# A change to a kernel

A Trainium2 kernel in Tile. Each change is traced through the code before it is run; then its result is given, and at the end why.

## The inputs

From the reference program:

~~~python
D_MODEL = 1024
BATCH = 1
SEQ = 512
DEPTH = 1
GRID_W = 64
CTX_LEN = 256
HEAD_DIM = 64
A_HEADS = 8
A_KV_HEADS = 2
A_GROUP = A_HEADS // A_KV_HEADS
A_WIDTH = A_HEADS * HEAD_DIM
B_HEADS = 4
B_V_DIM = 2 * HEAD_DIM
B_WIDTH = B_HEADS * B_V_DIM
N_BRANCH = 2
A_Q_COLS = A_HEADS * HEAD_DIM
A_KV_COLS = A_KV_HEADS * HEAD_DIM
B_QK_COLS = B_HEADS * 2 * HEAD_DIM
IN_SPLIT = [A_Q_COLS, A_KV_COLS, A_KV_COLS, B_QK_COLS, B_QK_COLS, B_WIDTH, D_MODEL, D_MODEL]
IN_COLS = sum(IN_SPLIT)
IN_OFFSETS = [int(v) for v in np.cumsum(IN_SPLIT)[:-1]]
ROPE_THETA = 10000.0
AXIS_PAIRS = HEAD_DIM // 4
Q_BLOCK = 128
N_EXPERTS = 32
TOP_K = 4
D_EXPERT = D_MODEL
SWIGLU_LIMIT = 7.0
SWIGLU_ALPHA = 1.702
MOE_BLOCK = 128
N_MOD = 6
EPS = 1e-6
SUBLN_EPS = 1e-5
kernel_name = "hybrid_gqa_diffattn_moe_dit_block"
~~~

The reference program's inputs, by name, type and shape:

~~~text
x: float32 [1, 512, 1024]
c: float32 [1, 1024]
ctx: float32 [1, 256, 1024]
c_ctx: float32 [1024]
w_ada: float32 [1, 1024, 6144]
b_ada: float32 [1, 6144]
norm_attn: float32 [1, 1024]
w_in: float32 [1, 1024, 4352]
q_norm_a: float32 [1, 64]
k_norm_a: float32 [1, 64]
q_norm_b: float32 [1, 64]
k_norm_b: float32 [1, 64]
lambda_q1: float32 [1, 64]
lambda_k1: float32 [1, 64]
lambda_q2: float32 [1, 64]
lambda_k2: float32 [1, 64]
subln_b: float32 [1, 128]
w_oa: float32 [1, 512, 1024]
w_ob: float32 [1, 512, 1024]
w_out: float32 [1, 1024, 1024]
norm_mlp: float32 [1, 1024]
router_w: float32 [1, 1024, 32]
router_b: float32 [1, 32]
w_gate: float32 [1, 32, 1024, 1024]
b_gate: float32 [1, 32, 1024]
w_up: float32 [1, 32, 1024, 1024]
b_up: float32 [1, 32, 1024]
w_down: float32 [1, 32, 1024, 1024]
b_down: float32 [1, 32, 1024]
~~~

## The kernel

This version passes the check below. Parts that the changes do not touch are left out, as marked.

~~~python
import math
from contextlib import ExitStack
import concourse.bass as bass
import concourse.tile as tile
from concourse import mybir
from concourse._compat import with_exitstack
FT = mybir.dt.float32
FR = mybir.dt.float32r
BF = mybir.dt.bfloat16
I32 = mybir.dt.int32
AF = mybir.ActivationFunctionType
OP = mybir.AluOpType
AX = mybir.AxisListType.X
PSUM = bass.MemoryType.PSUM
DRAM = bass.MemoryType.DRAM
T, TC, D, E = 512, 256, 1024, 32
NK = D // 128
# ... lines 18 to 22 left out
FIXED, SMALL, SLOTS = 1, 16, 64
# ... lines 24 to 30 left out
):
    nc = tc.nc
    PE, ACT, DVE, POOL, SP = nc.tensor, nc.scalar, nc.vector, nc.gpsimd, nc.sync
# ... lines 34 to 38 left out
    const = ctx.enter_context(tc.tile_pool(name="const", bufs=1))
    def open_pool(name, side=None, space=None, stack=None):
        s = stack if stack is not None else ctx
# ... lines 42 to 47 left out
    def mm(o, l, r, start, stop):
        PE.matmul(o, l, r, start=start, stop=stop)
    def rep(ap, n):
        return ap[:, None, :].to_broadcast([ap.shape[0], n, ap.shape[1]])
    def col(ap, n):
        return ap[:, :, None].to_broadcast([ap.shape[0], ap.shape[1], n])
    marks = const.tile([128, 2, 128], FT, name="marks")
    SP.dma_start(marks, marks_in.rearrange("p (a q) -> p a q", a=2))
    ident = marks[:, 0]
    identr = const.tile([128, 128], FR, name="identr")
    DVE.tensor_copy(identr, ident)
    before = const.tile([128, 128], BF, name="before")
    DVE.tensor_copy(before, marks[:, 1])
    ones_b = const.tile([128, 128], BF, name="ones_b")
    DVE.memset(ones_b, 1.0)
# ... lines 63 to 65 left out
    POOL.iota(iota_e, pattern=[[1, E]], base=0, channel_multiplier=0, allow_small_or_imprecise_dtypes=True)
    slots1 = const.tile([128, 128], FT, name="slots1")
    POOL.iota(slots1, pattern=[[1, 128]], base=1, channel_multiplier=0, allow_small_or_imprecise_dtypes=True)
    slots2 = const.tile([128, 128], FT, name="slots2")
    POOL.iota(slots2, pattern=[[0, 2], [1, 64]], base=1, channel_multiplier=0, allow_small_or_imprecise_dtypes=True)
# ... lines 71 to 73 left out
    aux = const.tile([128, 2, 4, E], FT, name="aux")
    rkm = const.tile([128, 4, E], FT, name="rkm")
    cap = const.tile([128, E], FT, name="cap")
    def tokens_of(a):
        POOL.iota(a[:, 0], pattern=[[128, 4], [0, E]], base=-T, channel_multiplier=1,
                  allow_small_or_imprecise_dtypes=True)
    tokens_of(aux)
# ... lines 81 to 85 left out
    gv = open_pool("gv", "left", stack=gst)
    wst = ExitStack()
    wp = open_pool("wp", "left", stack=wst)
    acc2 = gv.tile([128, 2, D], FT, name="acc")
    acc = [acc2[:, j] for j in range(2)]
    gm_bc = gv.tile([128, D], FT, name="gm")
    right = ExitStack()
    base = open_pool("base", "right", stack=right)
    gA = [base.tile([128, 4, T], FT, name=f"g{j}") for j in range(2)]
    yA = base.tile([128, 4, T], FT, name="y")
    rsq = base.tile([128, 4, 16], FT, name="rsq")
    gsub = base.tile([128, 1], FT, name="gsub")
    nlam = base.tile([128, 1], FT, name="nlam")
    cp = open_pool("cp", "right", stack=right)
    cTH = cp.tile([128, NK, TC], FR, name="cH")
    cTL = cp.tile([128, NK, TC], FR, name="cL")
    hst = ExitStack()
    hp = open_pool("hp", "right", stack=hst)
    hTH = hp.tile([128, NK, T], FR, name="hTH")
# ... lines 105 to 113 left out
    def widen(stack):
        wide.append(open_pool("wp2", "left", stack=stack))
# ... lines 116 to 122 left out
    def load_raw(ap, a, b):
        raw = block("wraw", a, b, FT, 2)
        SP.dma_start(raw, ap)
        return raw
    def split_w(raw, sub=None, at=None):
        a, b = raw.shape[1], raw.shape[2]
        if at is None:
            h, l = block("wh", a, b, FR, 3), block("wl", a, b, FR, 3)
        else:
            h, l = at[:, 0], at[:, 1]
        ACT.copy(h, raw)
        (sub or DVE).tensor_sub(l, raw, h)
# ... lines 135 to 137 left out
    def rsqrt(pool, v, y, n, bufs=2):
        t = pool.tile([128, n], FT, name=f"rs_t{n}", bufs=bufs)
        DVE.tensor_scalar(y.bitcast(I32), v.bitcast(I32), 1, None, op0=OP.logical_shift_right)
# ... lines 141 to 148 left out
    ps = open_pool("ps0", space=PSUM, stack=pst)
# ... lines 150 to 154 left out
    PE.transpose(p_cols[:, :41], cr, ident[:41, :41])
# ... lines 156 to 161 left out
    DVE.tensor_scalar(s2, s2, 0.5, 0.5, op0=OP.mult, op1=OP.add)
# ... lines 163 to 167 left out
    DVE.reduce_sum(fold, ident.rearrange("p (j m) -> p m j", m=32)[:, 0:2], axis=AX)
    ms = sp.tile([128, 8], FT, name="ms")
    rr = sp.tile([128, 8], FT, name="rr")
    def normalized(src, nt, o, junk):
        v, r = ms[:, o:o + nt], rr[:, o:o + nt]
        for i in range(nt):
            ACT.activation(junk, src[:, i], AF.Square, scale=1.0 / 32.0, accum_out=v[:, i:i + 1])
        DVE.tensor_scalar(v, v, EPS, None, op0=OP.add)
        rsqrt(sp, v, r, nt)
        for i in range(nt):
            DVE.tensor_scalar(src[:, i], src[:, i], r[:, i:i + 1], None, op0=OP.mult)
    def channels(ps, src, nt, k, dst, bufs):
        p = ps.tile([128, 4, 128], FT, name="ptr", bufs=bufs)
        for i in range(nt):
            PE.transpose(p[:, i], src[:, i, k * 128:(k + 1) * 128], ident)
        ACT.copy(dst, p[:, :nt].rearrange("p i t -> p (i t)"))
    def tables():
        chans = sp.tile([128, 8, HD], FT, name="h32", bufs=2)
        SP.dma_start(chans, chans_in.to_broadcast([128, 8 * HD]).rearrange("p (j d) -> p j d", d=HD))
# ... lines 187 to 193 left out
        DVE.reduce_sum(le, lp, axis=AX)
        ACT.activation(le, le, AF.Exp)
        DVE.tensor_sub(nlam, le[:, 1:2], le[:, 0:1])
        DVE.tensor_scalar(nlam, nlam, LAM_INIT, None, op0=OP.subtract)
        for j in range(4):
            POOL.tensor_mul(rope[j][:, 0], rt[:, 0], rep(gains[:, j], 4))
            g2 = gains[:, j].rearrange("p (d two) -> p d two", two=2)
            s4 = rt[:, 1].rearrange("p i (d two) -> p i d two", two=2)
            o2 = rope[j][:, 1].rearrange("p i (d two) -> p i d two", two=2)
            for a in range(2):
                POOL.tensor_mul(o2[:, :, :, a], s4[:, :, :, a], rep(g2[:, :, 1 - a], 4))
# ... lines 205 to 207 left out
    def columns(hf):
        for n in (2 * hf, 2 * hf + 1):
            row = xin[:, n % 2, 0:512] if hf else hraw[6 + n]
            (ACT.copy if n % 2 else DVE.tensor_copy)(row, p_mod[:, n])
            for j in range(4 * n, 4 * n + 4):
                mm(p_mc[:, j], row[:, (j % 4) * 128:(j % 4 + 1) * 128], fold, True, True)
        js = slice(8 * hf, 8 * hf + 8)
        DVE.tensor_add(md[:, js], p_mc[:, js], col(cols[:, 24 + 8 * hf:32 + 8 * hf], 2))
    for hf in range(2):
        raws = []
        for k in range(NK):
            w = w_ada[k * 128:(k + 1) * 128, hf * D:(hf + 1) * D].rearrange("p (o d) -> p o d", o=1)
            if k % 2 == 0:
                raw = sp.tile([128, 1, D], FT, name="araw", bufs=4)
                SP.dma_start(raw, w)
            else:
                raw = load_raw(w, 1, D)
            raws.append(raw)
            if k % 2:
                for n in range(2):
                    for b in (k - 1, k):
                        rows_ = slice(32 * (b % 4), 32 * (b % 4) + 32)
                        PE.matmul(p_mod[rows_, 2 * hf + n], sil32[:, b], raws[b][:, 0, n * 512:(n + 1) * 512],
                                  start=b < 4, stop=b >= 4, skip_group_check=True)
# ... lines 232 to 254 left out
    def modulated(raw, k, w, H, L):
        n = raw.shape[1]
        h = sp.tile([128, 512], FT, name="h32", bufs=2)
        ACT.activation(H, raw, AF.Identity, bias=Bc[:, k, w:w + 1], scale=Ac[:, k, w:w + 1])
        POOL.tensor_scalar(h[:, :n], raw, Ac[:, k, w:w + 1], Bc[:, k, w:w + 1], op0=OP.mult, op1=OP.add)
        DVE.tensor_sub(L(), h[:, :n], H)
    hTL = []
    def low(k):
        hTL.append(hp.tile([128, T], FR, name=f"l{k}"))
# ... lines 264 to 268 left out
    def product3(p, h, l, wh, wl, first, last):
        mm(p, h, wh, first, False)
        mm(p, h, wl, False, False)
        mm(p, l, wh, False, last)
    def product3g(p, wh, wl, h, l, first, last):
        mm(p, wh, h, first, False)
        mm(p, wl, h, False, False)
        mm(p, wh, l, False, last)
    late = []
    def flush(n=0):
        while len(late) > n:
# ... lines 280 to 288 left out
    def project(ps, ws, width, tiles, done, each, lag=1, then=None):
        out = None
        for i in tiles:
# ... lines 292 to 295 left out
            late.append(done(i, p))
# ... lines 297 to 299 left out
    def qk_post(pp, p, nh, j, i, is_q, bufs=2):
        n = nh * HD
        src = p[:, :n]
        sq = pp.tile([128, 512], FT, name="sq", bufs=bufs)
        ACT.activation(sq[:, :n], src, AF.Square, scale=0.125)
        v = pp.tile([128, nh], FT, name=f"v{nh}", bufs=2)
        DVE.reduce_sum(v, sq[:, :n].rearrange("p (h d) -> p h d", d=HD), axis=AX)
        DVE.tensor_scalar(v, v, EPS, None, op0=OP.add)
        r = pp.tile([128, nh], FT, name=f"y{nh}", bufs=2)
        rsqrt(pp, v, r, nh)
        s3 = src.rearrange("p (h d) -> p h d", d=HD)
# ... lines 311 to 322 left out
        S = rope[j][:, 1, i].rearrange("p (d two) -> p d two", two=2)
# ... lines 324 to 328 left out
    def split2(dst, src, sub):
        ACT.copy(dst[:, :, 0], src)
        sub.tensor_sub(dst[:, :, 1], src, dst[:, :, 0])
    def heads_transposed(ps, src, dst, i):
        for hh in range(2):
            pt = ps.tile([128, 4, 128], FR, name="ptr", bufs=2)
            for h in range(4):
                PE.transpose(pt[:, h], src[:, 4 * hh + h].rearrange("p a d -> p (a d)"), identr)
            ACT.copy(dst[:, 4 * hh:4 * hh + 4, i * 128:(i + 1) * 128], pt)
    pj = ExitStack()
    ps = open_pool("psA", space=PSUM, stack=pj)
    p_kva, pks = [], []
    for _ in range(3):
        pk = ps.tile([128, 2, 256], FT, name="pk", bufs=3)
        mm(pk.rearrange("p i c -> p (i c)"), before[:, 0:1].to_broadcast([128, 128]),
           ones_b[:, 0:1].to_broadcast([128, 512]), True, False)
        p_kva += [pk[:, 0], pk[:, 1]]
        pks.append(pk)
    w_kva = []
    for kc in range(4):
        w_kva.append(split_w(raw_kva[kc], at=sp.tile([128, 2, 2, 256], FR, name="araw", bufs=4)))
# ... lines 350 to 365 left out
    QTA = [base.tile([128, 4, T], FR, name=f"g{2 + j}") for j in range(2)]
    KHA = ap_.tile([128, 2, T + TC], FR, name="KHA")
    KLA = ap_.tile([128, 2, T + TC], FR, name="KLA")
    VAs = ap_.tile([128, 6, 2, 128], FR, name="VAs")
    pp = open_pool("pp", "right", stack=pj)
    def qa_done(i, p):
        o = qk_post(pp, p, 8, 0, i, True)
        q2 = pp.tile([128, 8, 2, HD], FR, name="q2", bufs=2)
        split2(q2, o, DVE)
        def pe():
            for hh in range(2):
                pt = ps.tile([128, 4, 128], FR, name="ptr", bufs=2)
                for h in range(4):
                    PE.transpose(pt[:, h], q2[:, 4 * hh + h].rearrange("p a d -> p (a d)"), identr)
                ACT.copy(QTA[hh][:, :, i * 128:(i + 1) * 128], pt)
        return pe
    def kva_done(t):
# ... lines 383 to 385 left out
        sq = pp.tile([128, 2, 2, HD], FT, name="sq", bufs=2, padded_shape=[128, 2, 4, HD])
# ... lines 387 to 390 left out
        DVE.reduce_sum(v, sq, axis=AX)
        v = v.rearrange("p i h -> p (i h)")
        DVE.tensor_scalar(v, v, EPS, None, op0=OP.add)
        r = pp.tile([128, 2, 2], FT, name="y4", bufs=2)
        rsqrt(pp, v, r.rearrange("p i h -> p (i h)"), 4)
        o = pp.tile([128, 2, 2, HD], FT, name="qr", bufs=2, padded_shape=[128, 2, 4, HD])
        DVE.tensor_mul(o, s4, r[:, :, :, None].to_broadcast([128, 2, 2, HD]))
        if t == 2:
            DVE.tensor_mul(o, o, gains[:, None, 1:2].to_broadcast([128, 2, 2, HD]))
        else:
            halves = [a.rearrange("p i h (d two) -> p i h d two", two=2) for a in (sq, o)]
            S = rope[1][:, 1, i:i + 2].rearrange("p i (d two) -> p i d two", two=2)
            for a in range(2):
                DVE.tensor_mul(halves[0][:, :, :, :, a], halves[1][:, :, :, :, 1 - a],
                               S[:, :, None, :, a].to_broadcast([128, 2, 2, HD // 2]))
            DVE.tensor_mul(o, o, rope[1][:, 0, i:i + 2, None, :].to_broadcast([128, 2, 2, HD]))
            DVE.tensor_add(o, o, sq)
        k2s = []
        for b in range(2):
            o4 = o[:, b, :, None, :].to_broadcast([128, 2, 2, HD])
            k2 = pp.tile([128, 2, 2, 2, HD], FR, name="k2", bufs=4)
            ACT.copy(k2[:, 0], o4)
            POOL.tensor_sub(k2[:, 1], o4, k2[:, 0])
            k2s.append(k2)
        def pe(b):
            pt = ps.tile([128, 2, 2, 128], FR, name="ptr", bufs=2)
            for hl in range(2):
                for h in range(2):
                    PE.transpose(pt[:, hl, h], k2s[b][:, hl, h].rearrange("p a d -> p (a d)"), identr)
            ts = slice((i + b) * 128, (i + b + 1) * 128)
            ACT.copy(KHA[:, :, ts], pt[:, 0])
            ACT.copy(KLA[:, :, ts], pt[:, 1])
# ... lines 423 to 425 left out
    for i in range(4):
# ... lines 427 to 431 left out
        late.append(qa_done(i, p))
# ... lines 433 to 451 left out
    fill = gates(lambda m: ps.tile([128, T], FT, name="pp", bufs=3) if m <= 1 else ps.tile([128, T], FT, name="pg", bufs=1),
# ... lines 453 to 458 left out
    ps = open_pool("psB", space=PSUM, stack=at)
    def scores(ps, tp, q_of, kh, kl, rs, P, sm):
        S = ps.tile([128, 768], FT, name="S", bufs=2, padded_shape=[128, 1024])
        for n0, n1 in ((0, 512), (512, 768)):
            mm(S[:, n0:n1], q_of[0], kh[:, n0:n1], True, False)
            mm(S[:, n0:n1], q_of[1], kl[:, n0:n1], False, True)
        mx = tp.tile([128, 1], FT, name="mx", bufs=4)
        DVE.reduce_max(mx, S, axis=AX)
# ... lines 467 to 469 left out
    def p_transposed(ps, Ps, kp):
        pt = ps.tile([128, 2, 256], FT, name="pt", bufs=2)
        for a in range(2):
            for qi in range(2):
                kt = 2 * kp + a
                PE.transpose(pt[:, a, qi * 128:(qi + 1) * 128], Ps[qi][:, kt * 128:(kt + 1) * 128], ident)
        return pt
    class UnitA:
        def __init__(self, qp, h):
            self.qp, self.h, self.kv, self.P, self.t = qp, h, h // 4, [], []
        def scores(self, qi):
            i, h = self.qp * 2 + qi, self.h
            P = tp.tile([128, 768], FT, name="P", bufs=6)
# ... lines 483 to 488 left out
            self.P.append(P)
        def transpose(self, kp):
            pt = p_transposed(ps, self.P, kp)
            H = tp.tile([128, 2, 256], FR, name="ptH", bufs=3)
            L = tp.tile([128, 2, 256], FR, name="ptL", bufs=3)
            ACT.copy(H, pt)
            DVE.tensor_sub(L, pt, H)
            self.t.append((H, L))
        def values(self, kp):
            if kp == 0:
                self.yp = ps.tile([128, 256], FT, name="yp", bufs=1, padded_shape=[128, 512])
            H, L = self.t[kp]
            for a in range(2):
                kt = 2 * kp + a
                mm(self.yp, VAs[:, kt, self.kv], H[:, a], kt == 0, False)
                mm(self.yp, VAs[:, kt, self.kv], L[:, a], False, kt == 5)
# ... lines 505 to 511 left out
    for n_unit, u in enumerate([UnitA(qp, h) for qp in range(2) for h in range(8)] + [None]):
# ... lines 513 to 540 left out
    KTB = bp.tile([128, 8, T + TC], FR, name="KTB")
# ... lines 542 to 545 left out
    ps = open_pool("psD", space=PSUM, stack=pj)
    def kb_done(i, p):
        o = qk_post(pp, p, 8, 3, i, False)
        k2 = pp.tile([128, 8, 2, HD], FR, name="q2", bufs=2)
# ... lines 550 to 561 left out
    def ada_rest(a, j, k):
        raw = load_raw(w_ada[k * 128:(k + 1) * 128, (2 + j) * D:(3 + j) * D].rearrange("p (o d) -> p o d", o=1), 1, D)
        DVE.scalar_tensor_tensor(a, raw[:, 0], sil[:, k, 0:1], a, op0=OP.mult, op1=OP.add)
    def ada_end(p, a, scale):
        for n in range(2):
            ns = slice(n * 512, (n + 1) * 512)
            mm(p[:, ns], ones_f, a[:, ns], True, True)
            ACT.activation(a[:, ns], p[:, ns], AF.Copy, scale=scale)
    ada_begin(acc[0], 0)
    ada_begin(acc[1], 1)
    ada_begin(gm_bc, 3)
    ada_todo = [(a, j, k) for k in range(NK) for a, j in ((acc[0], 0), (acc[1], 1), (gm_bc, 3))]
# ... lines 574 to 578 left out
    QBt = cp.tile([128, 4, 512], FT, name="cH")
# ... lines 580 to 582 left out
    gB = [base.tile([128, 4, T], FT, name=f"g{2 + j}") for j in range(2)]
    fill = gates(lambda m: ps.tile([128, T], FT, name="pg", bufs=1) if m > 1 else ps.tile([128, T], FT, name="pp", bufs=6),
# ... lines 585 to 606 left out
    ps = open_pool("psE", space=PSUM, stack=pe_)
# ... lines 608 to 610 left out
    yB = cp.tile([128, 4, T], FT, name="cL")
    def queries(u):
        h, i0 = u.h, 2 * u.qp
        q4 = QBt[:, i0:i0 + 2, h * 128:(h + 1) * 128].rearrange("p i (m d) -> p m i d", m=2)
        qds = [tp.tile([128, 2, 2, 2, HD], FR, name=f"qd{hl}", bufs=1) for hl in range(2)]
        for m in range(2):
            q_dup = q4[:, m, :, None, :].to_broadcast([128, 2, 2, HD])
            ACT.copy(qds[0][:, m], q_dup)
            POOL.tensor_sub(qds[1][:, m], q_dup, qds[0][:, m])
        def pe():
            u.q = []
            for hl in range(2):
                QT = tp.tile([128, 2, 256], FR, name=f"qt{hl}", bufs=2)
                pq = ps.tile([128, 4, 128], FR, name="pt", bufs=2)
                for j in range(4):
                    PE.transpose(pq[:, j], qds[hl][:, j // 2, j % 2].rearrange("p a d -> p (a d)"), identr)
                ACT.copy(QT.rearrange("p m t -> p (m t)"), pq.rearrange("p i t -> p (i t)"))
                u.q.append(QT)
        return pe
    class UnitB:
        def __init__(self, h, qp):
            self.h, self.qp, self.P, self.t, self.pm = h, qp, [], [], []
        def scores(self, qi, m):
            i, h = self.qp * 2 + qi, self.h
            P = tp.tile([128, 768], FT, name="P", bufs=4)
# ... lines 636 to 643 left out
            self.pm.append(P)
            if m:
# ... lines 646 to 649 left out
                self.P.append(self.pm[0])
        def transpose(self, kp):
            pt = p_transposed(ps, self.P, kp)
            F = tp.tile([128, 2, 256], FT, name="ptF", bufs=2)
            ACT.copy(F, pt)
            self.t.append(F)
        def values(self, kp):
            for a in range(2):
                kt = 2 * kp + a
                mm(yp, VBt[:, kt, self.h * 128:(self.h + 1) * 128], self.t[kp][:, a], kt == 0, kt == 5)
        def end(self):
# ... lines 661 to 664 left out
            def pe():
                for qi in range(2):
                    i = qp * 2 + qi
                    mm(pv[:, 4 * h + i:4 * h + i + 1], sq[:, qi * 128:(qi + 1) * 128], ones_f[:, 0:1], True, True)
                if qp:
                    subln(h)
            late.append(pe)
    def subln(h):
# ... lines 673 to 678 left out
        def pe():
            p = ps.tile([128, T], FT, name="pt", bufs=2)
            for i in range(4):
                mm(p[:, i * 128:(i + 1) * 128], t[:, i:i + 1].to_broadcast([128, 128]), ident, True, True)
            DVE.scalar_tensor_tensor(yB[:, h], yB[:, h], gsub, p, op0=OP.mult, op1=OP.mult)
        late.append(pe)
    def merge_a(m, p):
        g = gA[m // 4][:, m % 4]
        DVE.scalar_tensor_tensor(g, g, 1.0, p, op0=OP.add, op1=OP.mult)
    yst = ExitStack()
    opened = {}
    def halves(name, src, sub):
        H, L = (opened["yp"].tile([128, 4, T], FR, name=name + c) for c in "HL")
        for k in range(4):
            ACT.copy(H[:, k], src[:, k])
            sub.tensor_sub(L[:, k], src[:, k], H[:, k])
        return H, L
    def filler(gate):
        yield from gate
# ... lines 698 to 700 left out
        acc.append(ac.tile([128, D], FT, name="ac"))
        ada_begin(acc[2], 2)
        yield from out_products(lambda m: ps.tile([128, T], FT, name="pg", bufs=1), w_oa, *halves("yA", yA, DVE),
# ... lines 704 to 708 left out
    for j, u in enumerate(units + [None]):
# ... lines 710 to 744 left out
    for k in range(NK):
        ada_rest(acc[2], 2, k)
# ... lines 747 to 750 left out
    for a, scale in ((acc[0], 0.5), (acc[1], 1.0)):
        ada_end(ps.tile([128, D], FT, name="S", bufs=2), a, scale)
    mTH, mTL = [], []
    def merge_b(m, p):
        a, b = gA[m // 4][:, m % 4], gB[m // 4][:, m % 4]
        DVE.scalar_tensor_tensor(b, b, 1.0, p, op0=OP.add, op1=OP.mult)
        DVE.tensor_add(b, b, a)
        if m % 4 == 3:
            j = m // 4
            h = base.tile([128, 4, T], FR, name=f"g{j}")
            l = base.tile([128, 4, T], FR, name="g2") if j else cp.tile([128, 4, T], FR, name="cH")
            for k in range(4):
                ACT.copy(h[:, k], gB[j][:, k])
                DVE.tensor_sub(l[:, k], gB[j][:, k], h[:, k])
            mTH.append(h)
            mTL.append(l)
    for _ in out_products(lambda m: ps.tile([128, 768], FT, name="S", bufs=2, padded_shape=[128, 1024])[:, :T],
                          w_ob, yBH, yBL, merge_b, DVE):
        pass
    yst.close()
    pe_.close()
    ex, f1 = ExitStack(), ExitStack()
    rp = open_pool("rp", "right", stack=right)
    fp = open_pool("fp", "right", stack=f1)
    ps = open_pool("psM", space=PSUM, stack=ex)
    braw = fp.tile([96, D], FT, name="hT", bufs=2)
    for j, b in enumerate((b_gate, b_up, b_down)):
        POOL.dma_start(braw[32 * j:32 * j + 32], b[0])
    x1s = [rp.tile([128, 2, D], FT, name=f"x1{j}") for j in range(2)]
    x1 = [x1s[i // 2][:, i % 2] for i in range(4)]
# ... lines 781 to 787 stand in the diff
    rb = fp.tile([128, E], FT, name="rb")
    POOL.dma_start(rb, router_b.to_broadcast([128, E]))
    bias = rp.tile([128, 2, D], FR, name="bias")
    DVE.memset(bias[64:128, 1].bitcast(FT), 0.0)
    sel = rp.tile([128, 2, E], FR, name="sel")
    DVE.memset(sel.bitcast(FT), 0.0)
    for j in range(0, 128, 32):
        DVE.tensor_copy(sel[j:j + 32, j // 64], identr[j:j + 32, j:j + 32])
    auxs = rp.tile([128, 4, E, 4], FR, name="auxs")
    DVE.memset(auxs.bitcast(FT), 0.0)
    DVE.tensor_copy(auxs[:, :, :, 0], aux[:, 0])
    rkms = rp.tile([128, 4, E], FT, name="rkms")
    perm = rp.tile([128, E], I32, name="perm")
    ties = rp.tile([128, E], FT, name="ties")
    POOL.iota(ties, pattern=[[-1, E]], base=E - 1, channel_multiplier=0, allow_small_or_imprecise_dtypes=True)
    for e in range(FIXED):
        POOL.memset(ties[:, e:e + 1], -1e5 * (e + 1))
    groups = rp.tile([128, 4], FT, name="groups")
    POOL.memset(groups, 0.0)
    for g in range(4):
        POOL.memset(groups[32 * g:32 * g + 32, g:g + 1], 1.0)
    diag = rp.tile([128, E], FT, name="diag")
    for g in range(4):
        DVE.tensor_copy(diag[32 * g:32 * g + 32], marks[32 * g:32 * g + 32, 0, 32 * g:32 * g + 32])
    xg = []
    for b, n in enumerate((D, 512)):
        t = rp.tile([128, n], FT, name=f"xg{b}")
        POOL.memset(t, 0.0)
        xg.append(t)
# ... lines 817 to 819 left out
            DVE.tensor_scalar(b, b, 1.0, None, op0=OP.add)
        o = 64 * (j % 2)
        ACT.copy(bias[o:o + 32, j // 2], b)
        DVE.tensor_sub(bias[o + 32:o + 64, j // 2], b, bias[o:o + 32, j // 2])
    rws = fp.tile([128, NK, E], FT, name="rws")
    mods = fp.tile([128, 2, NK], FT, name="mods")
    h2s, hTs = {}, {}
    def router_weights():
        pc = ps.tile([128, D], FT, name="py", bufs=1)[:, 0:2 * NK].rearrange("p (a k) -> p a k", a=2)
        for a, v in enumerate((sc_bc, sh_bc)):
            for k in range(NK):
                PE.transpose(pc[:, a, k:k + 1], v[0:1, k * 128:(k + 1) * 128], ident[:1, :1])
        DVE.tensor_copy(mods, pc)
        pb = ps.tile([128, D], FT, name="py", bufs=1)[:, 512:512 + E]
        for k in range(NK):
            mm(pb, mods[:, 1, k:k + 1].to_broadcast([128, 128]), rw[:, k], k == 0, k == NK - 1)
        DVE.tensor_add(rb, rb, pb)
        DVE.tensor_mul(rws, rw, col(mods[:, 0], E))
    def channels_x1(i, n):
        if n == 0:
            hTs[i] = fp.tile([128, NK, 128], FT, name="hT", bufs=2)
        pt = ps.tile([128, NK, 128], FT, name="pt", bufs=1)
        for k in range(4 * n, 4 * n + 4):
            PE.transpose(pt[:, k], x1[i][:, k * 128:(k + 1) * 128], ident)
# ... lines 844 to 850 stand in the diff
        xi, h2, hT = x1[i], h2s[i], hTs[i]
        ms = fp.tile([128, 1], FT, name="ms2", bufs=2)
        r = fp.tile([128, 1], FT, name="r1", bufs=2)
        DVE.scalar_tensor_tensor(ms, sqs[:, i, 0:1], EPS, sqs[:, i, 1:2], op0=OP.add, op1=OP.add)
        rsqrt(fp, ms, r, 1)
        DVE.scalar_tensor_tensor(h2, h2, r, sh_bc, op0=OP.mult, op1=OP.add)
        (ACT if i == 3 else POOL).dma_start(h2d[i * 128:(i + 1) * 128], h2)
        POOL.dma_start(out2[i * 128:(i + 1) * 128], xi)
        lg = fp.tile([128, E], FT, name="lg", bufs=2)
        mk = fp.tile([128, E], FT, name="mk", bufs=2)
        m8 = fp.tile([128, 8], FT, name="m8", bufs=2)
        def transposes():
            channels_x1(i, 1)
        def logits():
            py = ps.tile([128, D], FT, name="py", bufs=1)
            pl = py[:, 0:E]
            for k in range(NK):
                mm(pl, hT[:, k], rws[:, k], k == 0, k == NK - 1)
            DVE.scalar_tensor_tensor(lg, pl, r, rb, op0=OP.mult, op1=OP.add)
            DVE.max(m8, lg)
            gt = fp.tile([128, E], FT, name="gt", bufs=2)
            eq = fp.tile([128, E], FT, name="eq", bufs=2)
            need = fp.tile([128, 1], FT, name="need", bufs=2)
            DVE.tensor_scalar(gt, lg, m8[:, 3:4], None, op0=OP.is_gt)
            DVE.tensor_scalar(eq, lg, m8[:, 3:4], None, op0=OP.is_equal)
            DVE.reduce_sum(need, gt, axis=AX)
            DVE.tensor_scalar(need, need, -1.0, 4.0, op0=OP.mult, op1=OP.add)
            sc = fp.tile([128, E], FT, name="scn", bufs=2)
# ... lines 879 to 882 left out
            masks.append(mkb)
            DVE.tensor_add(mk, gt, eq)
        def ranks():
            pr = ps.tile([128, D], FT, name="py", bufs=1)[:, 512:512 + E]
            mm(pr, before, masks[i], True, i == 0)
            for j in range(i):
                mm(pr, ones_b, masks[j], False, j == i - 1)
            nv = fp.tile([128, 1], FT, name="nv", bufs=2)
            DVE.tensor_scalar(nv, m8[:, 0:1], -1.0, None, op0=OP.mult)
            ex = fp.tile([128, E], FT, name="ex", bufs=2)
            ACT.activation(ex, lg, AF.Exp, bias=nv)
            DVE.tensor_mul(ex, ex, mk)
            sm = fp.tile([128, 1], FT, name="sme", bufs=2)
            DVE.reduce_sum(sm, ex, axis=AX)
            DVE.reciprocal(sm, sm)
            DVE.tensor_scalar(aux[:, 1, i], ex, sm, None, op0=OP.mult)
            DVE.scalar_tensor_tensor(rkm[:, i], pr, 1.0, mk, op0=OP.add, op1=OP.mult)
# ... lines 900 to 905 left out
    sqs = fp.tile([128, 4, 2], FT, name="sqs")
    ws = out_group(0)
    for n in range(2):
        ns = slice(n * 512, (n + 1) * 512)
        for i in range(4):
            p = ps.tile([128, D], FT, name=("pg", "pu")[i % 2], bufs=1)[:, ns]
# ... lines 912 to 922 left out
            if n == 0 and i == 0:
                ada_end(ps.tile([128, D], FT, name="py", bufs=1), acc[2], 1.0)
                DVE.scalar_tensor_tensor(sc_bc, sc_bc, 1.0, nm, op0=OP.add, op1=OP.mult)
            if n == 0 and i == 3:
                ws = out_group(1)
            t = fp.tile([128, 512], FT, name="xt", bufs=2)
            DVE.tensor_mul(t, p, ga_bc[:, ns])
            DVE.tensor_add(x1[i][:, ns], x1[i][:, ns], t)
            ACT.activation(t, x1[i][:, ns], AF.Square, scale=1.0 / 32.0, accum_out=sqs[:, i, n:n + 1])
            if n:
                scaled(i, 1)
                stages.append(routed(i))
                if i:
                    stages[i - 1][1]()
            else:
                if i:
                    expert_bias(i - 1)
                if i == 2:
                    router_weights()
    wst.close()
    xp = open_pool("xp", "left", stack=ex)
    LARGE = E - FIXED - SMALL
    seq = []
    for j in range(E // 2):
        seq += [(j - 1 if j else None, False), (LARGE + j, True)]
    mats = [(w, e) for e in range(2) for w in (w_gate, w_up, w_down)]
    mats += [(w, e + a) for e in range(2, E, 2) for w in (w_gate, w_up, w_down) for a in range(2)]
# ... lines 950 to 959 stand in the diff
        if e < FIXED:
            return w[e, rows].rearrange("(p a) f -> p a f", p=128)
        if e not in number:
            r = seq[e][0]
            number[e] = nc.values_load(perm[0:1, r:r + 1], engines=[mybir.EngineType.SP], min_val=0, max_val=E - 1,
# ... lines 965 to 971 stand in the diff
            pool, tag = places[place_of_block[i]]
            raws[i] = pool.tile([128, 2, D], FT, name=tag)
            (POOL if 8 <= i < 12 else SP).dma_start(raws[i], weights_of(*order[i]))
    def used_up(i):
        free.append(place_of_block[i])
        if i >= len(places) or at_block[0] >= len(places):
            fetch()
    def ahead(n=BEFORE):
        while len(split) < n and at_split[0] < len(to_split):
            i, a = to_split[at_split[0]]
            if i not in raws:
                return
            wh = xp.tile([128, D], FR, name="wh", bufs=BEFORE + 1)
            ACT.copy(wh, raws[i][:, a])
            wl = xp.tile([128, D], FR, name="wl", bufs=BEFORE)
            DVE.tensor_sub(wl, raws[i][:, a], wh)
            split[i, a] = wh, wl
# ... lines 989 to 1004 stand in the diff
        r, small = seq[e]
        pi = ps.tile([128, NK, 128], FT, name="pt", bufs=1)[:, 0, 0:4]
# ... lines 1007 to 1013 stand in the diff
            DVE.tensor_scalar(ix, pi[:, 0:1], float(T), None, op0=OP.add)
        if e:
            DVE.reduce_sum(w, pi[:, 1:3], axis=AX)
        else:
            DVE.tensor_copy(w, pi[:, 1:2])
        place[e] = ix, w
    def by_place(t, small):
        return t.rearrange("t (n d) -> (t n) d", n=2) if small else t
    def gathered(e):
        small = seq[e][1]
        POOL.indirect_dma_start(
# ... lines 1025 to 1033 stand in the diff
    for j in range(4):
        mm(counts, ones_b, masks[j], j == 0, j == 3)
    key = fp.tile([128, E], FT, name="key")
    DVE.scalar_tensor_tensor(key, counts, float(E), ties, op0=OP.mult, op1=OP.add)
    DVE.tensor_copy(cap, counts)
    tmp = fp.tile([128, E], FT, name="tmp")
    own = fp.tile([128, 1], FT, name="own")
    DVE.tensor_mul(tmp, key, diag)
    DVE.reduce_sum(own, tmp, axis=AX)
    less = xp.tile([128, E], BF, name="less")
    DVE.tensor_scalar(less, key, own, None, op0=OP.is_lt)
    DVE.tensor_scalar(tmp, key, own, None, op0=OP.is_gt)
    rank = fp.tile([128, 1], FT, name="rank")
    DVE.reduce_sum(rank, tmp, axis=AX)
    blocks = xp.tile([128, 4, E], FT, name="blocks")
    halvesr = xp.tile([128, 2, E], FR, name="halvesr")
    at = fp.tile([128, E], FT, name="at")
# ... lines 1051 to 1075 stand in the diff
    gm2 = ep.tile([128, 512], FT, name="gm2")
    spread = [ep.tile([128, 2, 3, SLOTS], FR, name=f"spread{j}") for j in range(2)]
    for n in range(2):
        POOL.tensor_copy(gm2[64 * n:64 * n + 64], gm_bc[64 * n:64 * n + 64, n * 512:(n + 1) * 512])
        POOL.memset(spread[n].bitcast(FT), 0.0)
    parts_by = [1, 1, 2, 2, 2, 2, 3, 4]
    def product(p, X, w, e, hooks):
        small = seq[e][1]
        for k in range(NK):
            if k in hooks:
                hooks[k]()
            i, a = block_of[id(w), e, k // 2], k % 2
            if small:
                for n in range(2):
                    PE.matmul(p[64 * n:64 * n + 64], X[:, k], raws[i][:, a, n * 512:(n + 1) * 512], start=False, stop=True,
                              skip_group_check=True)
                if a:
                    used_up(i)
                ahead(parts_by[k])
            else:
                ahead(1)
                wh, wl = split.pop((i, a))
                for lhs, rhs in ((X[0], wh), (X[1], wh), (X[0], wl)):
                    for n in range(2):
# ... lines 1100 to 1109 stand in the diff
            X = ep.tile([128, NK, SLOTS], FT, name=name + "S")
            ACT.copy(X.rearrange("p (n c) t -> p n c t", n=2), pt[:, 0:4].rearrange("p c (n t) -> p n c t", n=2))
# ... lines 1112 to 1125 stand in the diff
            if j != 1:
                both[0] = ps.tile([128, 2, 512], FT, name="py", bufs=1)
            p = both[0][:, j % 2]
            s = spread[(e // 2) % 2]
            if j == 0:
                POOL.tensor_copy(s[:, :, 1], halvesr[:, :, r:r + 1].to_broadcast([128, 2, SLOTS]))
            for n in range(2):
                rows = s[:, u].rearrange("p g c -> p (g c)")[:, 64 - 64 * n:192 - 64 * n]
                mm(p, rows, bias[:, j // 2, n * 512:(n + 1) * 512], n == 0, n == 1)
            return p
        p = ps.tile([128, D], FT, name=("pg", "pu")[results[0] % 2], bufs=1)
        results[0] += 1
        rows = (halvesr[:, u, r:r + 1] if e else sel[:, u, 0:1]).to_broadcast([128, 128])
        for n in range(2):
            ns = slice(n * 512, (n + 1) * 512)
            mm(p[:, ns], rows, bias[:, j // 2, ns], True, False)
        return p
    X, G, A = {}, {}, {}
    def name_of(e):
        return "gS" if seq[e][1] else "gL"
    def gate(e, hooks={}):
        p = result(e, 0)
        product(p, X[e], w_gate, e, hooks)
        G[e] = ep.tile([128, p.shape[1]], FT, name=name_of(e))
        ACT.activation(G[e], p, AF.Gelu_apprx_sigmoid)
    def up(e, hooks={}):
        p = result(e, 1)
        product(p, X[e], w_up, e, hooks)
        DVE.tensor_scalar(p, p, LIMIT + 1.0, 1.0 - LIMIT, op0=OP.min, op1=OP.max)
        DVE.scalar_tensor_tensor(G[e], G[e], G_MAX, p, op0=OP.min, op1=OP.mult)
    def down(e, hooks={}):
        p = result(e, 2)
        product(p, A[e], w_down, e, hooks)
        small = seq[e][1]
        y = ep.tile([128, p.shape[1]], FT, name=name_of(e))
        DVE.scalar_tensor_tensor(y, p, place[e][1], gm2 if small else gm_bc, op0=OP.mult, op1=OP.mult)
        POOL.indirect_dma_start(
            out=by_place(out2, small), out_offset=bass.IndirectOffsetOnAxis(ap=place[e][0][:, 0:1], axis=0),
# ... lines 1164 to 1170 stand in the diff
    def hot(e):
        if e < E:
            ohs[e] = one_hot(e)
    def place_of(e):
        if e < E:
            placed(e, ohs.pop(e))
            gathered(e)
    def places_counted():
        pr = ps.tile([128, NK, 128], FT, name="pt", bufs=1)[:, 0, 0:E]
        mm(pr, ones_b, less, True, True)
        few, over = (ep.tile([128, E], FT, name=n) for n in ("few", "over"))
        DVE.tensor_scalar(few, pr, 4.0 * LARGE - 0.5, None, op0=OP.is_gt)
        DVE.tensor_scalar(over, pr, 4.0 * (E - FIXED) - 0.5, None, op0=OP.is_lt)
        DVE.tensor_mul(few, few, over)
        DVE.tensor_scalar(few, few, float(SLOTS - 128), 128.0, op0=OP.mult, op1=OP.add)
        DVE.tensor_sub(over, cap, few)
        DVE.tensor_copy(cap, few)
        cm = ep.tile([128, 1], FT, name="cm")
        DVE.reduce_max(cm, over, axis=AX)
        DVE.tensor_scalar(cm, cm, 0.0, None, op0=OP.max)
# ... lines 1191 to 1197 stand in the diff
        down(0, {1: lambda: input_of(2), 4: lambda: act_of(1)})
        down(1, {3: lambda: input_of(3)})
        for l in range(2, E, 2):
            gate(l, {0: lambda: hot(l + 2), 3: lambda: place_of(l + 2), 4: lambda: hot(l + 3), 7: lambda: place_of(l + 3)})
            gate(l + 1)
            up(l)
            up(l + 1, {5: lambda: act_of(l)})
            down(l, {1: lambda: input_of(l + 2), 5: lambda: act_of(l + 1)})
            down(l + 1, {3: lambda: input_of(l + 3)})
    ex.close()
    right.close()
    count = nc.values_load(cmax[0:1, 0:1], min_val=0, max_val=T)
    with tc.If(count > 0):
        vs = ExitStack()
        vp = open_pool("vp", stack=vs)
        ps = open_pool("psI", space=PSUM, stack=vs)
        xT = vp.tile([128, NK, T], FT, name="xT")
        acc = vp.tile([128, 4, D], FT, name="accv")
        POOL.memset(acc, 0.0)
        Wov = vp.tile([128, 4, E], FT, name="Wov")
        DVE.tensor_tensor(Wov, rkm, rep(cap, 4), op=OP.is_gt)
        DVE.tensor_mul(Wov, Wov, aux[:, 1])
        now = vp.tile([128, 1], FT, name="now")
        DVE.memset(now, 0.0)
        for i in range(4):
# ... lines 1223 to 1225 left out
            for k in range(NK):
                PE.transpose(p[:, k], t[:, k * 128:(k + 1) * 128], ident)
            ACT.copy(xT[:, :, i * 128:(i + 1) * 128], p)
        with tc.For_i(0, E, 1) as e:
# ... lines 1230 to 1235 left out
            for j, b in enumerate((b_gate, b_up, b_down)):
                SP.dma_start(gb[:, j], b[0][bass.ds(e, 1)].to_broadcast([128, D]))
            m = vp.tile([128, E], FT, name="vm")
            DVE.tensor_scalar(m, iota_e, now, None, op0=OP.is_equal)
            DVE.tensor_scalar(now, now, 1.0, None, op0=OP.add)
            for i in range(4):
# ... lines 1242 to 1246 left out
                for j, wt in enumerate((gw, uw)):
                    p = ps.tile([128, D], FT, name=f"vp{j}")
                    for n in range(2):
                        ns = slice(n * 512, (n + 1) * 512)
                        for k in range(NK):
                            mm(p[:, ns], xT[:, k, i * 128:(i + 1) * 128], wt[:, k, ns], k == 0, k == NK - 1)
                    t = vp.tile([128, D], FT, name=f"vg{j}")
                    DVE.tensor_add(t, p, gb[:, j])
                    gu.append(t)
# ... lines 1256 to 1263 left out
                for k in range(NK):
                    PE.transpose(p[:, k], u[:, k * 128:(k + 1) * 128], ident)
# ... lines 1266 to 1268 left out
                for n in range(2):
                    ns = slice(n * 512, (n + 1) * 512)
                    for k in range(NK):
                        mm(p[:, ns], aT[:, k], dw[:, k, ns], k == 0, k == NK - 1)
                DVE.tensor_add(u, p, gb[:, 2])
                DVE.scalar_tensor_tensor(acc[:, i], u, wc, acc[:, i], op0=OP.mult, op1=OP.add)
        for i in range(4):
            DVE.tensor_mul(acc[:, i], acc[:, i], gm_bc)
            POOL.dma_start(out2[i * 128:(i + 1) * 128], acc[:, i], accum_op=OP.add)
# ... lines 1278 to 1293 left out
def kernel(**inputs):
# ... lines 1295 to 1311 left out
    for name, a in feed:
        arrays[f"in_{name}_dram"] = a
        args.append(nc.dram_tensor(f"in_{name}_dram", a.shape, _mybir.dt.from_np(a.dtype), kind="ExternalInput").ap())
    for i, (shape, dtype) in enumerate(_OUTS):
        dt = _mybir.dt.from_np(_np.dtype(dtype))
        args.append(nc.dram_tensor(f"out_{i}_dram", shape, dt, kind="ExternalOutput").ap())
# ... lines 1318 to 1320 left out
    got = tuple(r.results[0][f"out_{i}_dram"] for i in range(len(_OUTS)))
    return got[0]
~~~

## The check

Each version is built for the chip and then run in the instruction-level simulator with its race detector on. The run must end, and the outputs must be finite and agree with the reference within bounds. A version can fail by a data race, a semaphore race, a deadlock, NaN or inf, wrong values, a read of memory that it has not written, or a refusal by the build. The simulator fills memory that was never written with NaN and refuses most reads of bytes that still belong to an earlier tile. Tile gives a tile its slot at its first write; tiles of one tag take their slots in the order in which the code first writes them, while other ready work may be reordered; a deadlock over slots is found when the kernel is built. The race detector takes semaphore waits and drains, with what follows from them, as order. Queue order serves between TensorE's matmuls and transposes, except in the row-tile case below; on another engine it does not order a compute instruction's write after an earlier compute instruction's read, whatever the distance. It also counts as data races, when nothing orders them, two engines on one PSUM bank and 32-partition quadrant, reads included; two matmuls from different row tiles of one tiling mode into one bank and quadrant; and two Pool instructions in which different Q7 cores both read or both write the same 16 partitions, the cores being counted from each operand's start partition. A wait on an engine's compute instruction covers its earlier compute instructions. Most reads of SBUF or PSUM bytes last written under another tensor's name are refused, padding included.

## Change 1, to the kernel above

~~~diff
--- before.py
+++ after.py
@@ -781,7 +781,7 @@
     for i in range(4):
         POOL.dma_start(x1[i], x2[i * 128:(i + 1) * 128])
     ga_bc, sh_bc, sc_bc = acc
-    nm = fp.tile([128, D], FT, name="h2", bufs=2)
+    nm = fp.tile([128, D], FT, name="h2", bufs=3)
     POOL.dma_start(nm, norm_mlp.to_broadcast([128, D]))
     rw = fp.tile([128, NK, E], FT, name="rw")
     POOL.dma_start(rw, router_w[0].rearrange("(k p) e -> p k e", p=128))
@@ -844,7 +844,7 @@
         ACT.copy(hTs[i][:, 4 * n:4 * n + 4], pt[:, 4 * n:4 * n + 4])
     def scaled(i, n):
         if n == 0:
-            h2s[i] = fp.tile([128, D], FT, name="h2", bufs=2)
+            h2s[i] = rp.tile([128, 2, D], FT, name="raw2")[:, 0] if i == 3 else fp.tile([128, D], FT, name="h2", bufs=3)
         ns = slice(n * 512, (n + 1) * 512)
         (DVE if i == 3 and n else POOL).tensor_mul(h2s[i][:, ns], x1[i][:, ns], sc_bc[:, ns])
     def routed(i):
@@ -950,10 +950,11 @@
     order = [(w, e, cs) for w, e in mats for cs in range(4)]
     to_split = [(i, a) for i, (w, e, cs) in enumerate(order) if not seq[e][1] for a in range(2)]
     block_of = {(id(w), e, cs): i for i, (w, e, cs) in enumerate(order)}
-    places = [(rp, f"raw{j}") for j in range(3)] + [(base, "y"), (cp, "cL"), (base, "g3"), (base, "g0"), (base, "g1"),
-              (cp, "cH"), (base, "g2"), (rp, "x10"), (gv, "acc"), (rp, "x11")]
+    places = [(rp, "raw0"), (rp, "raw1"), (base, "y"), (cp, "cL"), (base, "g3"), (base, "g0"), (base, "g1"), (cp, "cH"),
+              (base, "g2"), (rp, "x10"), (gv, "acc"), (rp, "x11"), (rp, "raw2")]
     number, raws, split = {}, {}, {}
     at_block, at_split, BEFORE = [0], [0], 4
+    known = [12]
     free, place_of_block = list(range(len(places))), {}
     def weights_of(w, e, cs):
         rows = slice(cs * 256, (cs + 1) * 256)
@@ -965,7 +966,7 @@
                                        skip_runtime_bounds_check_because="a permutation of the experts' numbers")
         return w[bass.ds(number[e], 1), rows].rearrange("o (p a) f -> p (o a) f", p=128)
     def fetch(n=len(order)):
-        while free and at_block[0] < n:
+        while free and at_block[0] < min(n, known[0]):
             i = at_block[0]
             at_block[0] += 1
             place_of_block[i] = free.pop(0)
@@ -989,16 +990,32 @@
             at_split[0] += 1
             if a:
                 used_up(i)
+    def every_other(src, k):
+        return src[:, k // 2 * 256:k // 2 * 256 + 256].rearrange("p (c a) -> p a c", a=2)[:, k % 2]
     place = {}
+    x0 = ps.tile([128, D], FT, name="pg", bufs=1)
+    for n in range(2):
+        mm(x0[:, n * 512:(n + 1) * 512], before[:, 0:1].to_broadcast([128, 128]),
+           ones_b[:, 0:1].to_broadcast([128, 512]), True, True)
+    oh0 = []
+    def first_input(i):
+        oh0.append(xp.tile([128, 128], FT, name=f"oh{i}"))
+        DVE.tensor_scalar(oh0[i], slots1, rkm[:, i, 0:1], None, op0=OP.is_equal)
+        for k in range(NK):
+            PE.matmul(x0[:, k * 128:(k + 1) * 128], every_other(h2s[i], k), oh0[i], start=False, stop=True,
+                      skip_group_check=True)
     with tc.high_priority(300):
         stages[3][0]()
         stages[2][2]()
+        for i in range(3):
+            first_input(i)
         stages[3][1]()
         stages[3][2]()
+        first_input(3)
     def one_hot(e):
-        oh = xp.tile([128, 4, 128], FR if e else FT, name="oh", bufs=1)
+        oh = xp.tile([128, 4, 128], FR, name="oh", bufs=1)
         r, small = seq[e]
-        of = (rkms[:, :, r:r + 1] if e else rkm[:, :, 0:1]).to_broadcast([128, 4, 128])
+        of = rkms[:, :, r:r + 1].to_broadcast([128, 4, 128])
         DVE.tensor_tensor(oh, rep(slots2 if small else slots1, 4), of, op=OP.is_equal)
         return oh
     def placed(e, oh):
@@ -1007,7 +1024,7 @@
         ix = xp.tile([128, 1], I32, name="ix", bufs=6)
         w = xp.tile([128, 1], FT, name="wsl", bufs=6)
         for i in range(4):
-            mm(pi if e else pi[:, 0:2], oh[:, i], auxs[:, i, r] if e else aux[:, :, i, 0], i == 0, i == 3)
+            mm(pi if e else pi[:, 0:2], oh[:, i] if e else oh0[i], auxs[:, i, r] if e else aux[:, :, i, 0], i == 0, i == 3)
         if small:
             DVE.scalar_tensor_tensor(ix, pi[:, 0:1], 2.0, none, op0=OP.mult, op1=OP.add)
         else:
@@ -1025,9 +1042,7 @@
             out=xg[e % 2], out_offset=None, in_=by_place(h2d, small),
             in_offset=bass.IndirectOffsetOnAxis(ap=place[e][0][:, 0:1], axis=0),
             bounds_check=(2 * T if small else T) - 1, oob_is_err=False)
-    ada_end(ps.tile([128, D], FT, name="pg", bufs=1), gm_bc, 1.0)
-    placed(0, one_hot(0))
-    gathered(0)
+    ada_end(ps.tile([128, NK, 128], FT, name="pt", bufs=1).rearrange("p k t -> p (k t)"), gm_bc, 1.0)
     fetch(2)
     srt = ps.tile([128, D], FT, name="py", bufs=1)
     counts = srt[:, 0:E]
@@ -1051,25 +1066,29 @@
     DVE.tensor_scalar(at, iota_e, rank, None, op0=OP.is_equal)
     for g in range(4):
         DVE.tensor_scalar(blocks[:, g], at, groups[:, g:g + 1], None, op0=OP.mult)
-    ecol = fp.tile([128, 1], FT, name="ecol")
+    ecol = xp.tile([128, 1], FT, name="ecol")
     DVE.tensor_mul(tmp, iota_e, diag)
     DVE.reduce_sum(ecol, tmp, axis=AX)
-    mm(srt[:, 32:32 + E], ecol.to_broadcast([128, 128]), blocks[:, 0], True, True)
-    DVE.tensor_copy(perm, srt[:, 32:32 + E])
-    for a, t in enumerate((rkm, aux[:, 1])):
-        PE.transpose(srt[:, 512 + 128 * a:640 + 128 * a], t.rearrange("p i e -> p (i e)"), ident)
-    bye = fp.tile([128, 2, 128], FT, name="bye")
-    DVE.tensor_copy(bye, srt[:, 512:768].rearrange("p (a t) -> p a t", a=2))
-    for a in range(2):
-        mm(srt[:, 768 + 128 * a:896 + 128 * a], bye[:, a], blocks.rearrange("p g e -> p (g e)"), True, True)
     for u in range(2):
         POOL.tensor_add(halvesr[:, u], blocks[:, 2 * u], blocks[:, 2 * u + 1])
-    with tc.manual_schedule(engines={mybir.EngineType.Activation, mybir.EngineType.DVE}):
+    bye = xp.tile([128, 2, 128], FT, name="oh", bufs=1, padded_shape=[128, 4, 128])
+    def sorted_first():
+        mm(srt[:, 32:32 + E], ecol.to_broadcast([128, 128]), blocks[:, 0], True, True)
+        DVE.tensor_copy(perm, srt[:, 32:32 + E])
+        known[0] = len(order)
+        fetch()
+        for a, t in enumerate((rkm, aux[:, 1])):
+            PE.transpose(srt[:, 512 + 128 * a:640 + 128 * a], t.rearrange("p i e -> p (i e)"), ident)
+        DVE.tensor_copy(bye, srt[:, 512:768].rearrange("p (a t) -> p a t", a=2))
+    def sorted_then():
+        for a in range(2):
+            mm(srt[:, 768 + 128 * a:896 + 128 * a], bye[:, a], blocks.rearrange("p g e -> p (g e)"), True, True)
         DVE.tensor_copy(rkms, srt[:, 768:896].rearrange("p (i e) -> p i e", i=4))
         weights = srt[:, 896:1024].rearrange("p (i e) -> p i e", i=4)
         DVE.tensor_copy(auxs[:, :, :, 1], weights)
         DVE.tensor_sub(auxs[:, :, :, 2], weights, auxs[:, :, :, 1])
-        ahead(3)
+    with tc.manual_schedule(engines={mybir.EngineType.Activation, mybir.EngineType.DVE}):
+        ahead(2)
     f1.close()
     ep = open_pool("ep", "right", stack=ex)
     fetch()
@@ -1100,10 +1119,11 @@
                         ns = slice(n * 512, (n + 1) * 512)
                         mm(p[:, ns], lhs[:, k], rhs[:, ns], False, k == NK - 1 and rhs is wl)
                 ahead(BEFORE if e == 0 and w is w_gate else min(BEFORE, NK - 1 - k))
-    def every_other(src, k):
-        return src[:, k // 2 * 256:k // 2 * 256 + 256].rearrange("p (c a) -> p a c", a=2)[:, k % 2]
     def transposed(src, small, name):
-        pt = ps.tile([128, NK, 128], FT, name="pt", bufs=1)
+        if src is None:
+            pt = x0.rearrange("p (k t) -> p k t", k=NK)
+        else:
+            pt = ps.tile([128, NK, 128], FT, name="pt", bufs=1)
         if small:
             for k in range(4):
                 PE.transpose(pt[:, k], every_other(src, k), ident)
@@ -1112,14 +1132,14 @@
             return X
         H = ep.tile([128, NK, 128], FR, name=name + "H")
         L = ep.tile([128, NK, 128], FR, name=name + "L")
-        for k in range(NK):
+        for k in range(NK if src is not None else 0):
             PE.transpose(pt[:, k], every_other(src, k), ident)
         for n in range(2):
             ks = slice(4 * n, 4 * n + 4)
             ACT.copy(H[:, ks], pt[:, ks])
             DVE.tensor_sub(L[:, ks], pt[:, ks], H[:, ks])
         return H, L
-    results, both = [0], [None]
+    results, both = [1], [None]
     def result(e, j):
         u, (r, small) = j % 2, seq[e]
         if small:
@@ -1164,7 +1184,7 @@
             in_=y, in_offset=None, bounds_check=(2 * T if small else T) - 1, oob_is_err=False, compute_op=OP.add)
     def input_of(e):
         if e < E:
-            X[e] = transposed(xg[e % 2], seq[e][1], "x")
+            X[e] = transposed(xg[e % 2] if e else None, seq[e][1], "x")
     def act_of(e):
         A[e] = transposed(G[e], seq[e][1], "a")
     ohs = {}
@@ -1191,7 +1211,7 @@
         DVE.tensor_copy(cmax, cm)
     with tc.manual_schedule(engines={mybir.EngineType.PE, mybir.EngineType.Activation, mybir.EngineType.DVE}):
         input_of(0)
-        gate(0, {1: lambda: hot(1), 4: lambda: place_of(1)})
+        gate(0, {1: sorted_first, 2: lambda: placed(0, None), 3: sorted_then, 4: lambda: hot(1), 6: lambda: place_of(1)})
         up(0, {2: lambda: hot(2), 3: lambda: input_of(1), 5: lambda: place_of(2)})
         gate(1, {1: lambda: hot(3), 3: lambda: place_of(3), 5: lambda: act_of(0)})
         up(1, {4: places_counted})
~~~

### Trace

**1. Hunks in order.**
- `nm` takes tag `h2` with `bufs=3`, and `h2s[0..2]` follow. `h2s[3]` becomes half of an `rp` tile `raw2`.
- `places` is reordered so that `raw2` is index 12. `known=[12]` caps `fetch`.
- `x0` is new (PSUM tag `pg`, 2 banks), with zeroing matmuls. `oh0..oh3` in `xp` hold one-hots. `first_input` accumulates into `x0`. `one_hot` loses its e=0 arm.
- `placed(0)` reads `oh0`. `gathered(0)` is removed. `ada_end` for `gm_bc` moves from `pg` to `pt`.
- `ecol` moves to `xp`, and `bye` to `xp` tag `oh`. The sorting is cut into `sorted_first` and `sorted_then`, called as hooks of `gate(0)`. `ahead(3)` becomes `ahead(2)`.
- `transposed(None)` reads `x0`. `results` starts at 1. Hooks `hot(1)` and `place_of(1)` move to k=4 and k=6.

**2. Slots of `h2`.** First writes in order: `nm`, `h2s[0]`, `h2s[1]`, `h2s[2]`. With three slots the fourth tile needs the slot of `nm`. Its reader is `DVE.scalar_tensor_tensor(sc_bc, sc_bc, 1.0, nm, ...)` at n=0, i=0, and `scaled` needs that `sc_bc` anyway. `h2s[0..2]` then stay alive until `first_input(2)`, with no later `h2` tile. No cycle is found.

**3. `h2s[3]` in `raw2`.** Only `[:, 0]` is written (512 columns per `scaled` call, two calls) and only `[:, 0]` is read: by the DVE finish, by the ACT-queue store to `h2d`, and by `first_input(3)`. Does a fetch overwrite it early? Place 12 is reached only by block 12, and `min(n, known[0])` holds block 12 until `sorted_first`, traced after `first_input(3)`. Tile makes the new `raw2` wait for the store and the PE reads.

**4. The fetch loop by hand.** `fetch(2)` puts blocks 0 and 1 in `raw0` and `raw1`. `ahead(2)` splits (0,0) and (0,1), and `used_up(0)` appends place 0; since 2 < 13, it does not fetch. After `f1.close()`, `fetch()` takes blocks 2 to 11 into `y`, `cL`, `g3`, `g0`, `g1`, `cH`, `g2`, `x10`, `acc`, `x11`. Free is then [12, 0].

In `gate(0)` k=0, `ahead(4)` splits (1,0), (1,1), (2,0) and frees place 1. At k=1 `sorted_first` raises `known` and fetches blocks 12, 13 and 14 into places 12, 0 and 1. From there `at_block` is 15, above 13, so each `used_up` fetches.

Block 12 is order (w_gate, e=1). Blocks 0 to 11 are exactly e=0, which needs no `perm`. So the first `values_load` is traced after `DVE.tensor_copy(perm, ...)`. Could the SP wait on `perm` block weights that `gate(0)` needs earlier? Blocks 2 to 7 on SP and 8 to 11 on Pool are traced before it, and their places hold tiles whose visible readers do not depend on `gate(0)`. At the end of `down(0)`, thirteen places hold blocks 20 to 32, so the first split of e=2 has its block.

**5. Zeroing `x0`.** `before[:, 0:1]` must be zero. `ranks` uses `before` to count earlier tokens, so column 0, which has none before it, is zero. Two matmuls with start set cover 512 columns each, a bank each, on 128 partitions. The written bits are then set everywhere in `x0`, and `start=False` matmuls add, as the Trainium skill states under PSUM. No other matmul starts a group in those banks while `x0` is live.

**6. Values in `x0`.** The stationary operand is `every_other(h2s[i], k)`, [128 tokens, 128 channels], and the moving one is `oh0[i]`, [128 tokens, 128 slots], both fp32. The output is [channel, slot], columns k*128 on. The old path gathered rows by the same `slots1 == rkm` match and transposed with the same `every_other`, giving `pt[:, k]` as [channel, slot]. The layouts agree. A slot without a token gives zero, as the cleared `xg` did. A rank above 128 matches nothing, as before.

Is `h2s[i]` final? `routed(i)` finishes `h2` outside its stage functions, and all four ran in the loop. Is `rkm[:, i]` ready? `ranks(2)` and `ranks(3)` are called just before their uses. The calls for 0 and 1 are in lines left out; the old code read all four soon after the same block, and nothing between called them, so they precede it.

**7. `pg`, `pu` and `py`.** `x0` waits for the last out-product in `pg`, read by `DVE.tensor_mul(t, p, ...)`. `results` of 1 gives `gate(0)` tag `pu`, `up(0)` tag `pg`, `down(0)` tag `pu`. `input_of(0)` copies `x0` to H and L before `up(0)` in the manual order, so PE waits on reads that need no later PE work. Had `results` stayed 0, `gate(0)` would follow `input_of(0)` in `pg` too; no fault either way. `srt` in `py` lives to `sorted_then` at k=3; the next `py` is in `gate(1)`.

**8. `pt`.** Order: `channels_x1(3, 1)`, `ada_end`, `placed(0)` at k=2, `placed(1)` at k=6. Each is read by ACT or DVE before the next needs it. The `ada_end` view flattens [128,8,128] to [128,1024], each half one bank.

**9. Sort pieces after `f1.close()`.** `ecol`, `blocks` and `bye` are in `xp`, `perm`, `rkms` and `auxs` in `rp`, `aux` and `rkm` in `const`. `oh0` is in `xp`. No `fp` tile is read after the close. `bye` holds 1024 of the 2048 bytes of `oh` and is fully written before `sorted_then` reads it. `one_hot(1)` at k=4 overwrites it only after those matmuls.

Does `hot(1)` see `rkms`? It is written at k=3. `placed(1)` at k=6 reads `auxs` components 1 and 2, also written at k=3. `placed(0)` at k=2 needs only `aux` and `oh0`.

**10. PSUM sharing in `srt`.** `perm` is read from bank 0 and `bye` from bank 1. The k=3 matmuls into columns 768 on need `bye`, so they follow the DVE read. In `x0`, ACT reads bank 1 while DVE may read bank 0, but on one bank Tile orders the two.

**11. `gathered(0)` removed.** `xg[0]` is first gathered for e=2, over its memset. `place[0]` still feeds `down(0)`, written at k=2 of `gate(0)`. Accumulates into `out2` still follow the plain stores, which Tile orders.

**12. Space.** `fp` gains a 4 KiB slot and loses 1 KiB of `bye`; `xp` gains about 2 KiB. `const` and `wp` are partly left out, so no total can be formed; this remains the open risk.

**13. Weighing.** No visible fault is found. The riskiest new access is the SP fetch of block 12 over `h2s[3]` in `raw2`; `min(n, known[0])` closes it, because `known` grows only in `sorted_first`, after the last read is traced. The expected outcome is a pass, with a space refusal as the main alternative.

Verdict before the run: it passes the check (chance of passing: 79 in 100).

### Result

The version passed the check.

## Why change 1 passed

A near version read memory that it had not written, or went out of bounds:

~~~text
RuntimeError: Attempt to read data for sbuf tensor perm_5027 (id: 870) accessed memory that's potentially conflicting with
  - yBH_4803 (line 691, id: 842)
~~~

From that version to this one:

~~~diff
--- before.py
+++ after.py
@@ -955,4 +955,5 @@
     number, raws, split = {}, {}, {}
     at_block, at_split, BEFORE = [0], [0], 4
+    known = [12]
     free, place_of_block = list(range(len(places))), {}
     def weights_of(w, e, cs):
@@ -966,5 +967,5 @@
         return w[bass.ds(number[e], 1), rows].rearrange("o (p a) f -> p (o a) f", p=128)
     def fetch(n=len(order)):
-        while free and at_block[0] < n:
+        while free and at_block[0] < min(n, known[0]):
             i = at_block[0]
             at_block[0] += 1
@@ -996,5 +997,5 @@
     for n in range(2):
         mm(x0[:, n * 512:(n + 1) * 512], before[:, 0:1].to_broadcast([128, 128]),
-           ones_b[:, 0:1].to_broadcast([128, 512]), True, False)
+           ones_b[:, 0:1].to_broadcast([128, 512]), True, True)
     oh0 = []
     def first_input(i):
@@ -1002,5 +1003,5 @@
         DVE.tensor_scalar(oh0[i], slots1, rkm[:, i, 0:1], None, op0=OP.is_equal)
         for k in range(NK):
-            PE.matmul(x0[:, k * 128:(k + 1) * 128], every_other(h2s[i], k), oh0[i], start=False, stop=i == 3,
+            PE.matmul(x0[:, k * 128:(k + 1) * 128], every_other(h2s[i], k), oh0[i], start=False, stop=True,
                       skip_group_check=True)
     with tc.high_priority(300):
@@ -1075,4 +1076,6 @@
         mm(srt[:, 32:32 + E], ecol.to_broadcast([128, 128]), blocks[:, 0], True, True)
         DVE.tensor_copy(perm, srt[:, 32:32 + E])
+        known[0] = len(order)
+        fetch()
         for a, t in enumerate((rkm, aux[:, 1])):
             PE.transpose(srt[:, 512 + 128 * a:640 + 128 * a], t.rearrange("p i e -> p (i e)"), ident)
~~~

The weak point is the runtime expert number. Blocks 0 to 11 of `order` are exactly e=0, and `weights_of` returns early for `e < FIXED`. Block 12 is the first of e=1, where `nc.values_load(perm[0:1, r:r+1], ...)` reads `perm` with r=15. The change moves the only write, `DVE.tensor_copy(perm, srt[:, 32:32 + E])`, into `sorted_first`, traced as a hook of `gate(0)`. That is after the `fetch()` following `f1.close()`.

With thirteen places, `fetch(2)` and `ahead(2)` leave places 2 to 12 and 0 free, twelve in all. An unbounded `fetch()` would therefore take blocks 2 to 13 and trace the load of block 12 before any write of `perm`.

The near version lacks `known` and the `min`, and its message fits: a read of `perm_5027` hits bytes conflicting with `yBH_4803`, since `perm` had not yet been written there. The message names the pair; the block number comes from the code.

Here `while free and at_block[0] < min(n, known[0]):` stops at block 12. `known[0] = len(order)` and `fetch()` stand after the copy in `sorted_first`, so Tile sees a write before the read. The rule is the checker's: most reads of SBUF or PSUM bytes last written under another tensor's name are refused.

On a chip. No chip run of this version is shown, and a pass in the simulator leaves that open.

The trace in hindsight. Step 4 decided it: "the first `values_load` is traced after `DVE.tensor_copy(perm, ...)`", with blocks 2 to 11, then 12 to 14, correctly counted.

Step 13 credits the cap with guarding `h2s[3]`. False: the `fetch()` after `f1.close()` is already traced after `first_input(3)`, so uncapped it would still follow that read; the cap guards `perm`.

Step 3, "Place 12 is reached only by block 12", is false: `used_up` returns the place and later blocks reuse it.

Step 5's zero column of `before` and step 6's calls of `ranks` rest on left-out lines; step 12 left space open. The pass settles these for the simulator run.

To carry over. When the write of an index tile is moved into a later hook, count which prefetch first calls `values_load` on it, and check that the loop's bound holds that block back until after the write is traced.
